# A change to a kernel

A Trainium2 kernel in raw Bass. Each change is traced through the code before it is run; then its result is given, and at the end why.

## The inputs

From the reference program:

~~~python
D_MODEL = 1024
BATCH = 1
SEQ = 128
DEPTH = 2
DEC_BATCH = 1
DEC_SEQ = 512
PAST_LEN = 128
GRID_W = 64
N_MIXERS = 2
N_MLA_LAYERS = (DEPTH + 1) // 2
N_NAT_LAYERS = DEPTH // 2
MLA_HEADS = 16
MLA_NOPE_DIM = 64
MLA_ROPE_DIM = 32
MLA_V_DIM = 64
MLA_Q_LORA = 384
MLA_KV_LORA = 256
MLA_IN_DIM = MLA_Q_LORA + MLA_KV_LORA + MLA_ROPE_DIM
MLA_SCALE = (MLA_NOPE_DIM + MLA_ROPE_DIM) ** -0.5
ROPE_THETA = 10000.0
NAT_HEADS = 16
NAT_HEAD_DIM = D_MODEL // NAT_HEADS
NAT_SCALE = NAT_HEAD_DIM ** -0.5
WIN_H = 8
WIN_W = 16
Q_COLS = WIN_W
K_COLS = 2 * WIN_W
N_COL_BLOCKS = GRID_W // Q_COLS
N_EXPERTS = 16
N_GROUPS = 4
EXPERTS_PER_GROUP = N_EXPERTS // N_GROUPS
TOPK_GROUPS = 1
TOP_K = 2
D_EXPERT = 256
Q_BLOCK = 128
NORM_EPS = 1e-6
NEG_INF = -1e30
kernel_name = 'hybrid_mla_natten_grouped_moe_diffusion_step'
~~~

The reference program's inputs, by name, type and shape:

~~~text
x_prompt: float32 [1, 128, 1024]
x_sample: float32 [1, 512, 1024]
cache_mla_ckv: float32 [1, 1, 128, 256]
cache_mla_krope: float32 [1, 1, 128, 32]
cache_nat_k: float32 [1, 1, 128, 16, 64]
cache_nat_v: float32 [1, 1, 128, 16, 64]
c: float32 [1, 1024]
c_ctx: float32 [1024]
w_ada: float32 [2, 1024, 6144]
b_ada: float32 [2, 6144]
norm_mix: float32 [2, 1024]
norm_ffn: float32 [2, 1024]
norm_final: float32 [1024]
mla_w_in: float32 [1, 1024, 672]
mla_q_norm: float32 [1, 384]
mla_w_uq: float32 [1, 384, 1536]
mla_kv_norm: float32 [1, 256]
mla_w_ukv: float32 [1, 256, 2048]
mla_w_o: float32 [1, 1024, 1024]
nat_w_qkv: float32 [1, 1024, 3072]
nat_rpb: float32 [1, 16, 15, 31]
nat_w_o: float32 [1, 1024, 1024]
w_router: float32 [1024, 16]
router_bias: float32 [16]
moe_w_gate: float32 [2, 16, 1024, 256]
moe_w_up: float32 [2, 16, 1024, 256]
moe_w_down: float32 [2, 16, 256, 1024]
~~~

## The kernel

This version passes the check below. Parts that the changes do not touch are left out, as marked.

~~~python
from contextlib import ExitStack
import numpy as np
import concourse.bass as bass
from concourse import mybir
F32 = mybir.dt.float32
I32 = mybir.dt.int32
U32 = mybir.dt.uint32
ALU = mybir.AluOpType
ACT = mybir.ActivationFunctionType
AXX = mybir.AxisListType.X
P = 128
D = 1024
KD = D // P
NT = 5
CTX = 4
TOK = NT * P
DEPTH = 2
GRID_W, ROWS = 64, 8
H = 16
NOPE, ROPE, VD = 64, 32, 64
QD = NOPE + ROPE
QL, KVL = 384, 256
IN_DIM = QL + KVL + ROPE
MLA_SCALE = float(QD) ** -0.5
NAT_SCALE = 64.0 ** -0.5
E, G4, DE = 16, 4, 256
EPS = 1e-6
NEG = -1e30
LOCAL = 256
KEY0 = [0, 64, 192, 256]
VARIANT = [0, 1, 1, 2]
TOEP = 63
TSTART = [31, 23, 15]
TLEN = (TOEP - 15) * 8
XTILES = 9
MAXT = E + XTILES
SLOTS = (MAXT + 1) * P
NH = 768
MZ = 1340
C_ID, C_TRI, C_ONE = 0, 128, 256
C_MASK = 384
C_COS, C_SIN = 896, 960
C_TOK = 1024
# ... lines 44 to 46 left out
C_EPS = 1073
C_EVEN = 1074
NCONST = 1078
def constants():
# ... lines 51 to 53 left out
    c[:, C_TRI:C_TRI + P] = p[:, None] < p[None, :]
    c[:, C_ONE:C_ONE + P] = 1.0
    qc, kc = p // ROWS, np.arange(LOCAL) // ROWS
    for n, (q0, k0) in enumerate(((0, 0), (48, 32))):
        q, k = q0 + qc[:, None], k0 + kc[None, :]
        start = np.clip(q - 8, 0, GRID_W - 16)
        c[:, C_MASK + n * LOCAL:C_MASK + (n + 1) * LOCAL] = np.where((k >= start) & (k < start + 16), 0.0, NEG)
    inv = (10000.0 ** (-np.arange(8, dtype=np.float32) / 8)).astype(np.float32)
    for t in range(4):
        n = t * P + p
        ang = np.stack([(n % ROWS)[:, None] * inv, (n // ROWS)[:, None] * inv], 1).astype(np.float32)
        c[:, C_COS + 16 * t:C_COS + 16 * t + 16] = np.cos(ang).reshape(P, 16)
        c[:, C_SIN + 16 * t:C_SIN + 16 * t + 16] = np.sin(ang).reshape(P, 16)
# ... lines 67 to 73 left out
def build(nc, a, o):
    with ExitStack() as ctx:
        def sem(name):
            return ctx.enter_context(nc.semaphore(name))
        def sb(name, n, parts=P, dt=F32):
            return ctx.enter_context(nc.sbuf_tensor(name, [parts, n], dt))
        const = sb("const", NCONST)
        X = sb("resid", NT * D)
        W = sb("weights", 3 * 4096)
        HT = sb("ht", KD * TOK)
        R = sb("rows", 6 * D)
        BIG = sb("big", 20480)
# ... lines 86 to 89 left out
        st = sb("stats", 160)
# ... lines 91 to 95 left out
        PS = ctx.enter_context(nc.psum_tensor("PS", [P, 8 * 512], F32))
# ... lines 97 to 99 left out
        def x_(t):
            return X[:, t * D:(t + 1) * D]
        def row(i):
            return R[:, i * D:(i + 1) * D]
        def w_(slot, k, n):
            return W[:, slot * 4096:slot * 4096 + k * n].rearrange("p (k n) -> p k n", k=k)
        def big(off, n, k=None):
            assert off + n <= 20480
            v = BIG[:, off:off + n]
            return v if k is None else v.rearrange("p (k n) -> p k n", k=k)
        def bank(b, n=512, at=0):
            return PS[:, b * 512 + at:b * 512 + at + n]
        hT = HT[:, :].rearrange("p (k t) -> p k t", k=KD)
        O = HT[:, :].rearrange("p (t n) -> p t n", t=NT)
        OT = big(0, 5120, KD)
        HB = [big(7296 + i * D, D) for i in range(NT)]
# ... lines 116 to 119 left out
        mv = big(13824, 6144, 6)
# ... lines 121 to 125 left out
        PTm = [R[:, 2560 + i * 640:2560 + (i + 1) * 640] for i in range(2)]
# ... lines 127 to 129 left out
        qT = big(0, 5120, KD)
# ... lines 131 to 138 left out
        Pn = [R[:, 2304 + i * 384:2304 + (i + 1) * 384] for i in range(2)]
        PTn = [R[:, 3072 + i * 384:3072 + (i + 1) * 384] for i in range(2)]
# ... lines 141 to 148 left out
        toep = BIG[0:H, 12416:12416 + 2 * ROWS * TOEP * ROWS].rearrange("h (v r d a) -> h v r d a", v=2, r=ROWS, a=ROWS)
        rpbs = BIG[0:H, 4500:4500 + 31 * 15].rearrange("h (d r) -> h d r", r=15)
        zero = big(3400, D)
        def ada_bias(i):
            return rt[0:2, 0:1024] if 6 <= i < 12 else BIG[0:2, 5632:6656]
        modD = nc.dram_tensor("modrows", [DEPTH, 2, 6 * D], F32).ap()
        toepD = nc.dram_tensor("toeplitz", [16, H, 2 * ROWS, TLEN], F32).ap()
        hD = [nc.dram_tensor(f"hrows{l}", [TOK, D], F32).ap() for l in range(DEPTH)]
        slotD = [nc.dram_tensor(f"slots{l}", [SLOTS, 2], F32).ap() for l in range(DEPTH)]
        yD = nc.dram_tensor("yrows", [MAXT * P, D], F32).ap()
# ... lines 159 to 163 left out
        NORMS = ("m0", "f0", "m1", "f1", "fin")
# ... lines 165 to 167 left out
        STORED = ("f0", "f1", "fin")
        def stored(norm):
            return 16 * NT * (STORED.index(norm) + 1)
        def upto(norm, tiles):
            return NORMS.index(norm) * NT + tiles
# ... lines 173 to 178 left out
        g_mm, g_ed = ({n: sem(f"{n}_{x}") for n in ("win", "uq", "wo0", "vproj", "wo1")} for x in ("done", "taken_dve"))
        g_ea = {n: sem(f"{n}_taken_act") for n in ("win", "uq", "vproj")}
        l_sd, l_rs, l_n, l_tr, l_ta, l_td, l_rope, l_qr, k_rt, k_rc = (sem(n) for n in (
            "lat_sqrt", "lat_rstd", "lat_normed", "lat_transposed", "lat_T_act", "lat_T_dve",
            "k_rope_ready", "q_rope_ready", "krope_transposed", "krope_copied"))
        ATT = (0, 1)
        a_u, a_f = ([sem(f"att{l}_{n}") for l in ATT] for n in ("unit_filled", "unit_free"))
        a_mx, a_ex, a_ri, a_pt, a_pe, a_pv, a_o, o_tr, o_ta, o_td = (sem(f"att_{n}") for n in (
            "max", "exp", "rinv", "pT", "pT_sbuf", "pv", "o", "oT", "oT_act", "oT_dve"))
        def tiles_(l, n):
            return l * H * NT + n
        a_sx = sem("att1_scores_sbuf")
        b_in = [sem(f"bias_in{i}") for i in range(2)]
        b_ok = sem("bias_masked")
        qk_mm, qk_ea, qk_ed = sem("qkT_done"), sem("qkT_act"), sem("qkT_dve")
        kc_in, kc_tr, kc_ta, kc_td = sem("natcache_in"), sem("kcT_transposed"), sem("kcT_act"), sem("kcT_dve")
        ko_tr, ko_ca, ko_cd, ko_out, vs_in = (sem(n) for n in ("kout_transposed", "kout_act", "kout_dve", "kout_stored", "v_shifted"))
        rr_lg, rr_sg, rr_m, rr_cnt, rr_pos, rr_sc, rr_tab = (sem(n) for n in (
# ... lines 197 to 206 left out
        GAP_ADA = 8
        LOADS = [[("ada", 0, j) for j in range(4)] + [("win", 0, 0), ("win", 0, 1), ("ada", 0, 4), ("ada", 0, 5)]
# ... lines 209 to 211 left out
        def ada_bank(i):
            return 6 + i % 2 if i < 6 else 7 if i < 12 else 4 + i % (2 if i < 20 else 4)
        def source(what, l, j):
            return a["ada"][l, j] if what == "ada" else a["ukv"] if what == "ukv" else a[what][j]
        def w_wait(eng, what, l=0, j=0):
            g = 0 if (what, l, j) in LOADS[0] else 1
            n = LOADS[g].index((what, l, j))
            eng.wait_ge(w_in[g][n % 3], 16 * (n // 3 + 1))
            return n % 3
        UNITS = [("K", 0), ("Q", 0)]
# ... lines 222 to 225 left out
        AT = {u: i for i, u in enumerate(UNITS)}
        NS = H * NT
# ... lines 228 to 232 left out
            def bias_in(i):
                sp.dma_start(ada_bias(i), a["adab"][i // 12, i % 12]).then_inc(m_b, 16)
# ... lines 235 to 248 left out
            def static_load(g, n):
                if n >= 3:
                    sp.wait_ge(w_used[g], n - 2)
                src = source(*LOADS[g][n])
                slot = n % 3
                sp.dma_start(W[:, slot * 4096:slot * 4096 + src.shape[1]], src).then_inc(w_in[g][slot], 16)
                ada_out(g, n - 3)
# ... lines 256 to 265 left out
                def load_gu(e, par):
                    sp.dma_start(W[:, par * 4096:(par + 1) * 4096], a["gu"][l][e]).then_inc(e_gw[l][par], 16)
                def load_dn(e, par):
                    at = 2 * 4096 + par * 2048
                    sp.dma_start(W[:, at:at + 2048], a["down"][l][e]).then_inc(e_dw[l][par], 16)
# ... lines 271 to 301 left out
        def _(pool):
            chain = [0]
            def link(ins):
                chain[0] += 1
                ins.then_inc(s_pool, 1)
                pool.wait_ge(s_pool, chain[0])
            def spread(dst, l, cond, m, sm):
                pool.dma_start(dst, bass.AP(modD.tensor, ((l * 2 + cond) * 48 + m) * P, [[0, P], [1, D]])).then_inc(sm, 16)
            def rows_in(s, l, m):
                for c in range(2):
                    spread(row(c), l, c, m + 8, r_ab)
                    spread(row(2 + c), l, c, m, r_ab)
            def gates_in(s, l, m):
                for c in range(2):
                    spread(row(4 + c), l, c, m, r_g)
            def add_shift(s):
                for t in range(NT):
                    pool.wait_ge(n_ha, upto(s, t + 1))
                    pool.tensor_tensor(HB[t][:, 0:NH], HB[t][:, 0:NH], row(2 + t // CTX)[:, 0:NH], ALU.add).then_inc(n_h, 1)
# ... lines 321 to 340 left out
            def rotate(src, dst, t, nh):
                cs, sn = (const[:, c + 16 * t:c + 16 * t + 16].rearrange("p (x i) -> p x i", x=2).unsqueeze(1).to_broadcast([P, nh, 2, 8])
                          for c in (C_COS, C_SIN))
                tm = [ropet[:, n, 0:nh] for n in range(4)]
                x1, x2 = src[:, :, :, 0, :], src[:, :, :, 1, :]
                link(pool.tensor_tensor(tm[0], x1, cs, ALU.mult))
                link(pool.tensor_tensor(tm[1], x2, sn, ALU.mult))
                link(pool.tensor_tensor(tm[2], x1, sn, ALU.mult))
                link(pool.tensor_tensor(tm[3], x2, cs, ALU.mult))
                link(pool.tensor_tensor(dst[:, :, :, 0, :], tm[0], tm[1], ALU.subtract))
                return pool.tensor_tensor(dst[:, :, :, 1, :], tm[2], tm[3], ALU.add)
            def halves(v, nh):
                return v.rearrange("p (h x f i) -> p h x f i", h=nh, x=2, f=2)
            for t in range(4):
                link(rotate(halves(lat[:, t, QL + KVL:IN_DIM], 1), halves(krw[:, t, :], 1), t, 1))
            pool.tensor_copy(krw[:, 5, :], lat[:, CTX, QL + KVL:IN_DIM]).then_inc(l_rope, 1)
            pool.wait_ge(l_n, 10)
            pool.dma_start(o["ckv"], lat[:, CTX, QL:QL + KVL]).then_inc(s_out, 16)
            pool.wait_ge(s_out, 32)
            pool.nop().then_inc(l_qr, 1)
            pool.wait_ge(g_ea["uq"], 10)
            pool.wait_ge(g_ed["uq"], 10)
            for t in range(4):
                v = q[:, t, :].rearrange("p (h n) -> p h n", h=H)[:, :, NOPE:QD].rearrange("p h (x f i) -> p h x f i", x=2, f=2)
                link(rotate(v, v, t, H))
            pool.nop().then_inc(l_qr, 1)
            def combine_gathers(l, nxt):
                for t in range(NT):
                    if t >= 2:
                        pool.wait_ge(x_rdy, upto(nxt, t - 1) - NT)
                    for c in range(2):
                        n = 2 * t + c
                        pool.indirect_dma_start(cy[t % 2][c], None, yD, bass.IndirectOffsetOnAxis(ap=rti[:, n:n + 1], axis=0)).then_inc(c_in[t % 2], 16)
            def attention_1():
                add_shift("m1")
# ... lines 376 to 380 left out
                pool.wait_ge(n_hd, upto("m1", NT))
                for i in range(2):
                    link(pool.memset(biasb[i][:, :, LOCAL:], 0.0))
                def bias_tiles(h):
                    b = biasb[h % 2]
                    if h >= 2:
                        pool.wait_ge(a_sx, 4 * (h - 1))
                    for v in range(3):
                        off = (h * 2 + (v == 1)) * ROWS * TLEN + (TSTART[v] - 15) * ROWS
                        src = bass.AP(toepD.tensor, off, [[H * 2 * ROWS * TLEN, 16], [TLEN, ROWS], [1, LOCAL]])
                        pool.dma_start(b[:, v, 0:LOCAL], src).then_inc(b_in[h % 2], 16)
                    pool.wait_ge(b_in[h % 2], 48 * (h // 2 + 1))
                    for n, v in enumerate((0, 2)):
                        mask = const[:, C_MASK + n * LOCAL:C_MASK + (n + 1) * LOCAL]
                        pool.tensor_tensor(b[:, v, 0:LOCAL], b[:, v, 0:LOCAL], mask, ALU.add).then_inc(b_ok, 1)
                pool.wait_ge(s_toepd, 16 * 16)
                bias_tiles(0)
# ... lines 398 to 402 left out
                pool.wait_ge(g_ed["vproj"], 5)
                pool.dma_start(o["v"], nv[:, CTX, :]).then_inc(s_out, 16)
                pool.wait_ge(ko_out, 16)
                for i in range(3):
# ... lines 407 to 434 left out
                def tokens_in(rows, par):
                    pool.dma_start(info[:, 2 * par:2 * par + 2], slotD[l][rows, :]).then_inc(e_inf[l][par], 16)
                def gates_of(rows, par):
                    pool.dma_start(info[:, 4 + 2 * par:6 + 2 * par], slotD[l][rows, :]).then_inc(e_gt[l][par], 16)
                def rows_of(par):
                    pool.indirect_dma_start(gat[par], None, hD[l], bass.IndirectOffsetOnAxis(
                        ap=info[:, 2 * par:2 * par + 1].bitcast(U32), axis=0)).then_inc(e_gi[l][par], 16)
# ... lines 442 to 473 left out
        def _(pe):
            def transpose(dst, src, n=P):
                return pe.transpose(dst, src, const[0:n, C_ID:C_ID + n])
# ... lines 477 to 510 left out
            def gemm_unit(name, u, n, ks, lhs, rhs, done=None):
                if u >= 2:
                    pe.wait_ge(g_ea[name] if u % 2 == 0 else g_ed[name], u // 2)
                for k in range(ks):
                    ins = pe.matmul(bank(4 + u % 2, n), lhs(k), rhs(k), start=(k == 0), stop=(k == ks - 1))
                ins.then_inc(g_mm[name], 1)
# ... lines 517 to 554 left out
            for j in range(2):
# ... lines 556 to 560 left out
                pe.wait_ge(g_mm["uq"], (j + 1) * 10)
                pe.nop().then_inc(w_used[0], 1)
            w = w_(w_wait(pe, "ukv"), 2, 2048)
            for kt in range(6):
# ... lines 565 to 567 left out
            pe.wait_ge(g_mm["uq"], 44)
            pe.nop().then_inc(w_used[0], 1)
            def mla_pT(s):
                pe.wait_ge(a_ex, tiles_(0, s + 1))
                if s >= 1:
                    pe.wait_ge(a_pe, tiles_(0, s))
                n = NT if s % NT < CTX else 1
                for c in range(n):
                    ins = transpose(bank(4, P, c * P), Pm[s % 2][:, c * P:(c + 1) * P])
                ins.then_inc(a_pt, 1)
            def mla_pv(s):
                h, t = divmod(s, NT)
                pe.wait_ge(a_pe, tiles_(0, s + 1))
                if s >= 1:
                    pe.wait_ge(a_o, tiles_(0, s))
                tiles = list(range(5)) if t < CTX else [5]
                for c, kt in enumerate(tiles):
                    ins = pe.matmul(bank(6, VD), PTm[s % 2][:, c * P:(c + 1) * P], mv[:, kt, h * VD:(h + 1) * VD],
                                    start=(c == 0), stop=(c == len(tiles) - 1))
                ins.then_inc(a_pv, 1)
            pe.wait_ge(k_rc, 1)
            pe.wait_ge(g_ea["uq"], 22)
            pe.wait_ge(g_ed["uq"], 22)
            pe.wait_ge(l_qr, 2)
            for i, u in enumerate(UNITS):
                b = 2 * (i % 2)
                if i >= 2:
                    pe.wait_ge(a_f[0], i - 1)
                h = u[1]
                if u[0] == "K":
                    for kt in range(6):
                        ins = transpose(PS[0:NOPE, b * 512 + kt * P:b * 512 + (kt + 1) * P], kn[:, kt, h * NOPE:(h + 1) * NOPE])
                    ins.then_inc(a_u[0], 1)
                elif u[0] == "Q":
                    for t in range(NT):
                        ins = transpose(PS[0:QD, b * 512 + t * P:b * 512 + (t + 1) * P], q[:, t, h * QD:(h + 1) * QD])
                    ins.then_inc(a_u[0], 1)
                else:
                    t, s = u[2], h * NT + u[2]
                    if t == 0:
                        pe.wait_ge(a_f[0], max(AT["Q", h], AT["K", h]) + 1)
                    lhs = qTh[h % 2][0:QD, t * P:(t + 1) * P]
                    if t < CTX:
                        pe.matmul(bank(b), lhs, kTh[h % 2][0:QD, 0:512], start=True, stop=True)
                        ins = pe.matmul(bank(b + 1, P), lhs, kTh[h % 2][0:QD, 512:640], start=True, stop=True)
                    else:
                        ins = pe.matmul(bank(b, P), lhs, kTh[h % 2][0:QD, 640:768], start=True, stop=True)
                    ins.then_inc(a_u[0], 1)
                    if s >= 1:
                        mla_pT(s - 1)
# ... lines 618 to 648 left out
            def routing(l):
                pe.wait_ge(rr_m, l + 1)
                M = rt[:, MZ:MZ + 96]
                pe.matmul(bank(7, 96), ones, M, start=True, stop=False)
                for n in range(2, NT + 1):
                    pe.matmul(bank(7, 96 - n * E, n * E), ones, M[:, E:96 - (n - 1) * E], start=False, stop=False)
                ins = pe.matmul(bank(7, 80), tri, M[:, E:96], start=False, stop=True)
                ins.then_inc(rr_cnt, 1)
            def moe(l):
                pairs = None
                def rows_T(par, gi):
                    pe.wait_ge(e_gi[l][par], gi)
                    for c in range(KD):
                        ins = transpose(bank(3, P, c * P), gat[par][:, c * P:(c + 1) * P])
                    ins.then_inc(e_tr[l], 1)
                def gateup(par, w_ready, rows_ready):
                    pe.wait_ge(e_gw[l][par], w_ready)
                    pe.wait_ge(e_ta[l], rows_ready)
                    pe.wait_ge(e_td[l], rows_ready)
                    w = w_(par, KD, 512)
                    for k in range(KD):
                        ins = pe.matmul(bank(0), gatT[:, k, :], w[:, k, :], start=(k == 0), stop=(k == KD - 1))
                    ins.then_inc(e_gu[l], 1)
                def acts_T(ready):
                    pe.wait_ge(e_ac[l], ready)
                    for c in range(2):
                        ins = transpose(bank(5, P, c * P), actv[:, c * P:(c + 1) * P])
                    ins.then_inc(e_at[l], 1)
                def down(par, w_ready, acts_ready, free):
                    pe.wait_ge(e_dw[l][par], w_ready)
                    pe.wait_ge(e_ae[l], acts_ready)
                    pe.wait_ge(e_ya[l], free)
                    pe.wait_ge(e_yd[l], free)
                    w = W[:, 8192 + par * 2048:8192 + (par + 1) * 2048].rearrange("p (k n) -> p k n", k=2)
                    for n in range(2):
                        for k in range(2):
                            ins = pe.matmul(bank(1 + n), actT[:, k, :], w[:, k, n * 512:(n + 1) * 512], start=(k == 0), stop=(k == 1))
                    ins.then_inc(e_dn[l], 1)
# ... lines 687 to 723 left out
            for u in range(16):
# ... lines 725 to 729 left out
                if u >= 2:
                    pe.wait_ge(qk_ea if u % 2 == 0 else qk_ed, u // 2)
                b = (2, 0)[u % 2]
                m = u % 4
# ... lines 734 to 737 left out
                if u % 4 == 3:
                    pe.wait_ge(qk_mm, u + 1)
                    pe.nop().then_inc(w_used[1], 1)
            for j in range(2):
                w = w_(w_wait(pe, "qkv", 0, 4 + j), KD, 512)
                for t in range(NT):
                    gemm_unit("vproj", j * NT + t, 512, KD, lambda k: hT[:, k, t * P:(t + 1) * P], lambda k: w[:, k, :])
                if j == 0:
                    pe.wait_ge(qk_ea, 8)
                    pe.wait_ge(qk_ed, 8)
                    for c in range(KD):
                        ins = transpose(bank(0, P, c * P), kT[:, c, 512:640])
                    ins.then_inc(ko_tr, 1)
                pe.wait_ge(g_mm["vproj"], (j + 1) * NT)
                pe.nop().then_inc(w_used[1], 1)
            def nat_scores(s):
                h, t = divmod(s, NT)
                if s >= 4:
                    pe.wait_ge(a_f[1], s - 3)
                r, hp = (h % 2) * 64, h // 2
                lhs = qT[r:r + 64, hp, t * P:(t + 1) * P]
                if t < CTX:
                    pe.matmul(bank(s % 4, LOCAL), lhs, kT[r:r + 64, hp, KEY0[t]:KEY0[t] + LOCAL], start=True, stop=True)
                    ins = pe.matmul(bank(s % 4, P, LOCAL), lhs, kcT[r:r + 64, hp, :], start=True, stop=True)
                else:
                    ins = pe.matmul(bank(s % 4, P), lhs, kT[r:r + 64, hp, 512:640], start=True, stop=True)
                ins.then_inc(a_u[1], 1)
            def nat_pT(s):
                pe.wait_ge(a_ex, tiles_(1, s + 1))
                if s >= 2:
                    pe.wait_ge(a_pe, tiles_(1, s - 1))
                for c in range(3 if s % NT < CTX else 1):
                    ins = transpose(bank(4 + s % 2, P, c * P), Pn[s % 2][:, c * P:(c + 1) * P])
                ins.then_inc(a_pt, 1)
            def nat_pv(s):
                h, t = divmod(s, NT)
                pe.wait_ge(a_pe, tiles_(1, s + 1))
                if s >= 1:
                    pe.wait_ge(a_o, tiles_(1, s))
                cols = slice(h * VD, (h + 1) * VD)
                cache = nvc[:, cols]
                vals = [[nv[:, 0, cols], nv[:, 1, cols], cache], [nvs[:, 0, cols], nvs[:, 1, cols], cache],
                        [nvs[:, 1, cols], nvs[:, 2, cols], cache], [nv[:, 2, cols], nv[:, 3, cols], cache], [nv[:, 4, cols]]][t]
                for c, v in enumerate(vals):
                    ins = pe.matmul(bank(6, VD), PTn[s % 2][:, c * P:(c + 1) * P], v, start=(c == 0), stop=(c == len(vals) - 1))
                ins.then_inc(a_pv, 1)
            pe.wait_ge(ko_ca, 1)
            pe.wait_ge(ko_cd, 1)
            pe.wait_ge(g_ea["vproj"], 5)
            pe.wait_ge(g_ed["vproj"], 5)
            for s in range(NS + 3):
# ... lines 789 to 801 left out
        def _(act):
            chain = [0]
            def link(ins):
                chain[0] += 1
                ins.then_inc(s_act, 1)
                act.wait_ge(s_act, chain[0])
# ... lines 808 to 834 left out
            for u in range(0, 10, 2):
                act.wait_ge(g_mm["win"], u + 1)
                act.activation(lat[:, u % NT, u // NT * 336:(u // NT + 1) * 336], bank(4, 336), ACT.Copy).then_inc(g_ea["win"], 1)
            act.wait_ge(g_ea["win"], 5)
            act.wait_ge(g_ed["win"], 5)
# ... lines 840 to 842 left out
            for t in range(NT):
                link(act.activation(junk, lat[:, t, 0:QL], ACT.Square, accum_out=st[:, 80 + t:81 + t]))
                link(act.activation(junk[:, 0:KVL], lat[:, t, QL:QL + KVL], ACT.Square, accum_out=st[:, 85 + t:86 + t]))
            act.activation(st[:, 90:95], st[:, 80:85], ACT.Sqrt, scale=1.0 / QL, bias=const[:, C_EPS:C_EPS + 1]).then_inc(l_sd, 1)
            act.activation(st[:, 95:100], st[:, 85:90], ACT.Sqrt, scale=1.0 / KVL, bias=const[:, C_EPS:C_EPS + 1]).then_inc(l_sd, 1)
            for t in range(NT):
                act.wait_ge(l_tr, t + 1)
                act.activation(cqT[:, :, t * P:(t + 1) * P], bank(2 * (t % 2), QL).rearrange("p (c n) -> p c n", c=3), ACT.Copy).then_inc(l_ta, 1)
            act.wait_ge(k_rt, 1)
            link(act.activation(kTh[0][NOPE:QD, :], PS[0:ROPE, 0:768], ACT.Copy))
            act.activation(kTh[1][NOPE:QD, :], PS[0:ROPE, 0:768], ACT.Copy).then_inc(k_rc, 1)
            act.wait_ge(l_qr, 1)
            act.wait_ge(s_yz, 16 * (2 + XTILES - 1))
            act.wait_ge(m_cp, 6)
            for u in range(0, 20, 2):
                act.wait_ge(g_mm["uq"], u + 1)
                n, t = divmod(u, NT)
                act.activation(q[:, t, n * 384:(n + 1) * 384], bank(4, 384), ACT.Copy, scale=MLA_SCALE).then_inc(g_ea["uq"], 1)
            act.wait_ge(s_toepd, 16 * 16)
            for u in range(0, 24, 2):
# ... lines 863 to 865 left out
                act.activation(kn[:, kt, n * 256:(n + 1) * 256].rearrange("p (h c) -> p h c", h=4), src[:, :, 0:NOPE], ACT.Copy)
                act.activation(mv[:, kt, n * 256:(n + 1) * 256].rearrange("p (h c) -> p h c", h=4), src[:, :, NOPE:], ACT.Copy).then_inc(g_ea["uq"], 1)
            def o_out(l, s):
                h, t = divmod(s, NT)
                act.wait_ge(a_pv, tiles_(l, s + 1))
                act.wait_ge(a_ri, tiles_(l, s + 1))
                act.activation(O[:, t, h * VD:(h + 1) * VD], bank(6, VD), ACT.Copy, scale=st[:, 108 + s % 4:109 + s % 4]).then_inc(a_o, 1)
            for i, u in enumerate(UNITS):
                b = 2 * (i % 2)
                h = u[1]
                act.wait_ge(a_u[0], i + 1)
                if u[0] == "K":
                    act.activation(kTh[h % 2][0:NOPE, :], PS[0:NOPE, b * 512:b * 512 + 768], ACT.Copy).then_inc(a_f[0], 1)
                elif u[0] == "Q":
                    act.activation(qTh[h % 2][0:QD, :], PS[0:QD, b * 512:b * 512 + 640], ACT.Copy).then_inc(a_f[0], 1)
                else:
                    s = h * NT + u[2]
                    n = 640 if u[2] < CTX else P
                    act.wait_ge(a_mx, tiles_(0, s + 1))
                    if s >= 2:
                        act.wait_ge(a_pt, tiles_(0, s - 1))
                    if s >= 4:
                        act.wait_ge(a_ri, tiles_(0, s - 3))
                    act.activation(Pm[s % 2][:, 0:n], bank(b, n), ACT.Exp, bias=st[:, 100 + s % 4:101 + s % 4],
                                   accum_out=st[:, 104 + s % 4:105 + s % 4]).then_inc(a_ex, 1)
                    act.wait_ge(a_ex, tiles_(0, s + 1))
                    act.nop().then_inc(a_f[0], 1)
                    if s >= 2:
                        o_out(0, s - 2)
            o_out(0, NS - 2)
            o_out(0, NS - 1)
            def oT_half(l):
                for c in range(0, KD, 2):
                    act.wait_ge(o_tr, KD * l + c + 1)
                    act.activation(OT[:, c, :], bank(0, 640), ACT.Copy).then_inc(o_ta, 1)
            def scores(l):
                act.wait_ge(rr_lg, NT * (l + 1))
                act.activation(rt[:, 0:80], bank(6, 80), ACT.Sigmoid).then_inc(rr_sg, 1)
            def moe(l):
                def rows_T(ready):
                    act.wait_ge(e_tr[l], ready)
                    act.activation(gatT[:, 0:4, :], bank(3).rearrange("p (c n) -> p c n", c=4), ACT.Copy).then_inc(e_ta[l], 1)
                def sigmoid(ready, free):
                    act.wait_ge(e_gu[l], ready)
                    if free is not None:
                        act.wait_ge(e_ga[l], free)
                    act.activation(sig, bank(0, DE), ACT.Sigmoid).then_inc(e_sg[l], 1)
                def y_out(ready, par, free, rows):
                    act.wait_ge(e_dn[l], ready)
                    act.wait_ge(e_ys[l][par], free)
                    act.activation(yb[par][:, 0:512], bank(1), ACT.Copy).then_inc(e_ya[l], 1)
                    act.wait_ge(e_ya[l], ready + 1)
                    act.wait_ge(e_yd[l], ready + 1)
                    act.dma_start(yD[rows, :], yb[par]).then_inc(e_ys[l][par], 16)
                act.nop().then_inc(e_ya[l], 1)
                for p in range(2):
                    act.nop().then_inc(e_ys[l][p], 16)
                rows_T(1)
                sigmoid(1, None)
# ... lines 925 to 938 left out
            act.wait_ge(kc_tr, 1)
            act.activation(kcT[:, 0:4, :], bank(0).rearrange("p (c n) -> p c n", c=4), ACT.Copy).then_inc(kc_ta, 1)
            for u in range(0, 16, 2):
                if u == 8:
                    act.wait_ge(m_cp, 24)
                act.wait_ge(qk_mm, u + 1)
                dst = qT[:, u, :] if u < 8 else kT[:, u - 8, :]
                act.activation(dst, bank(2, 640), ACT.Copy, scale=NAT_SCALE if u < 8 else 1.0).then_inc(qk_ea, 1)
            def v_out(u):
                act.wait_ge(g_mm["vproj"], u + 1)
                j, t = divmod(u, NT)
                act.activation(nv[:, t, j * 512:(j + 1) * 512], bank(4), ACT.Copy).then_inc(g_ea["vproj"], 1)
            for u in (0, 2, 4):
                v_out(u)
            act.wait_ge(ko_tr, 1)
            act.activation(kout[:, 0:512], bank(0), ACT.Copy).then_inc(ko_ca, 1)
            for u in (6, 8):
                v_out(u)
            for s in range(NS + 3):
                if s < NS:
                    t = s % NT
                    act.wait_ge(a_mx, tiles_(1, s + 1))
                    if s >= 4:
                        act.wait_ge(a_ri, tiles_(1, s - 3))
                    if t < CTX:
                        src, n = Pn[s % 2], 384
                    else:
                        src, n = bank(s % 4, P), P
                        if s >= 2:
                            act.wait_ge(a_pt, tiles_(1, s - 1))
                    act.activation(Pn[s % 2][:, 0:n], src, ACT.Exp, bias=st[:, 100 + s % 4:101 + s % 4],
                                   accum_out=st[:, 104 + s % 4:105 + s % 4]).then_inc(a_ex, 1)
                if s >= 3:
                    o_out(1, s - 3)
            oT_half(1)
            norm("f1")
            scores(1)
# ... lines 976 to 978 left out
        def _(dve):
            chain = [0]
            def link(ins):
                chain[0] += 1
                ins.then_inc(s_dve, 1)
                dve.wait_ge(s_dve, chain[0])
            def tt(dst, x, y, op):
                return dve.tensor_tensor(dst, x, y, op)
            def norm(s):
                i = NORMS.index(s)
                sd, rs = (st[:, n + 5 * i:n + 5 * i + 5] for n in (25, 50))
                for t in range(NT + 2):
                    if t < NT:
# ... lines 992 to 996 left out
                        dve.scalar_tensor_tensor(out=HB[t], in0=x_(t), scalar=rs[:, t:t + 1], in1=row(t // CTX if s != "fin" else 0),
                                                 op0=ALU.mult, op1=ALU.mult).then_inc(n_ha, 1)
                        if s != "fin":
                            dve.wait_ge(n_ha, upto(s, t + 1))
                            tt(HB[t][:, NH:], HB[t][:, NH:], row(2 + t // CTX)[:, NH:], ALU.add).then_inc(n_hd, 1)
                    if t >= 2 and s != "fin":
                        dve.wait_ge(n_tr, upto(s, t - 1))
                        dve.tensor_copy(hT[:, 4:8, (t - 2) * P:(t - 1) * P],
                                        bank(2 * (t % 2) + 1).rearrange("p (c n) -> p c n", c=4)).then_inc(n_td, 1)
            def ada_rows(i):
                dve.wait_ge(m_mm, i + 1)
                dve.wait_ge(m_b, 16 * (i + 1))
                if i >= 1:
                    dve.wait_ge(m_st, 16 * i)
                bias = ada_bias(i)
                ins = tt(modrow, PS[0:2, ada_bank(i) * 512:ada_bank(i) * 512 + 512], bias[:, 0:512], ALU.add)
                if i % 12 in (2, 3, 8, 9):
                    link(ins)
                    ins = dve.scalar_tensor_tensor(out=modrow, in0=modrow, scalar=1.0, in1=bias[:, 512:1024], op0=ALU.add, op1=ALU.mult)
                ins.then_inc(m_cp, 1)
            dve.wait_ge(s_vt, 1)
            dve.tensor_copy(vecT[:, :], bank(6, 16)).then_inc(s_vc, 1)
            dve.wait_ge(s_vc, 1)
            dve.wait_ge(s_sg, 1)
            tt(condT[:, :].rearrange("p (k c) -> p c k", c=2), vecT[:, :].rearrange("p (c k) -> p c k", c=2),
               st[:, 144:160].rearrange("p (c k) -> p c k", c=2), ALU.mult).then_inc(s_cond, 1)
            dve.wait_ge(s_rpb, 16)
            link(dve.memset(toep, NEG))
            for v, (d0, d1) in enumerate(((0, 31), (7, 23))):
                for r in range(ROWS):
                    ins = dve.tensor_copy(toep[:, v, r, 16 + d0:16 + d1, :], rpbs[:, d0:d1, 7 - r:15 - r])
            ins.then_inc(s_toep, 1)
            for i in range(4):
                ada_rows(i)
            norm("m0")
            for u in range(1, 10, 2):
                dve.wait_ge(g_mm["win"], u + 1)
                dve.tensor_copy(lat[:, u % NT, u // NT * 336:(u // NT + 1) * 336], bank(5, 336)).then_inc(g_ed["win"], 1)
            dve.wait_ge(l_sd, 2)
            dve.reciprocal(st[:, 90:100], st[:, 90:100]).then_inc(l_rs, 1)
            dve.wait_ge(l_rs, 1)
            dve.wait_ge(s_par, 64)
            dve.wait_ge(g_ea["win"], 5)
            for t in range(NT):
                for (c0, c1), i in (((0, QL), 90), ((QL, QL + KVL), 95)):
                    dve.scalar_tensor_tensor(out=lat[:, t, c0:c1], in0=lat[:, t, c0:c1], scalar=st[:, i + t:i + t + 1],
                                             in1=latG[:, c0:c1], op0=ALU.mult, op1=ALU.mult).then_inc(l_n, 1)
            ada_rows(4)
            ada_rows(5)
            for t in range(6):
                dve.wait_ge(l_tr, t + 1)
                kt = (0, 1, 2, 3, 5, 4)[t]
                dve.tensor_copy(ckvT[:, :, kt * P:(kt + 1) * P], bank(2 * (t % 2) + 1, KVL).rearrange("p (c n) -> p c n", c=2)).then_inc(l_td, 1)
            dve.wait_ge(s_yz, 16 * (2 + XTILES - 1))
            dve.wait_ge(l_qr, 1)
            for u in range(1, 20, 2):
                dve.wait_ge(g_mm["uq"], u + 1)
                n, t = divmod(u, NT)
                dve.tensor_scalar(q[:, t, n * 384:(n + 1) * 384], bank(5, 384), MLA_SCALE, None, ALU.mult).then_inc(g_ed["uq"], 1)
            dve.wait_ge(s_toepd, 16 * 16)
            for u in range(1, 24, 2):
# ... lines 1058 to 1062 left out
            def rinv(l, s):
                dve.wait_ge(a_ex, tiles_(l, s + 1))
                if s >= 4:
                    dve.wait_ge(a_o, tiles_(l, s - 3))
                dve.reciprocal(st[:, 108 + s % 4:109 + s % 4], st[:, 104 + s % 4:105 + s % 4]).then_inc(a_ri, 1)
            def pT_out(l, s, dst, src, n):
                dve.wait_ge(a_pt, tiles_(l, s + 1))
                if s >= 2:
                    dve.wait_ge(a_pv, tiles_(l, s - 1))
                dve.tensor_copy(dst[:, 0:n], src).then_inc(a_pe, 1)
# ... lines 1073 to 1103 left out
                def v3(at, n=80, t=NT):
                    return rt[:, at:at + n].rearrange("p (t e) -> p t e", t=t)
# ... lines 1106 to 1112 left out
                def over(v, n):
                    return v.unsqueeze(2).to_broadcast([P, NT, n])
                def iota(at, n):
                    return const[:, at:at + n].unsqueeze(1).to_broadcast([P, NT, n])
                def reduce(dst, src, op):
                    link(dve.tensor_reduce(dst, src, AXX, op))
                def first_max(dst, v, n, mx, kmin, key):
                    reduce(mx, v, ALU.max)
                    link(tt(key, v, over(mx, n), ALU.is_equal))
                    link(dve.scalar_tensor_tensor(out=key, in0=key, scalar=-64.0, in1=iota(C_I16, n), op0=ALU.mult, op1=ALU.add))
                    reduce(kmin, key, ALU.min)
                    link(tt(dst, key, over(kmin, n), ALU.is_equal))
# ... lines 1125 to 1202 left out
                def rows_T(ready):
                    dve.wait_ge(e_tr[l], ready)
                    dve.tensor_copy(gatT[:, 4:8, :], bank(4).rearrange("p (c n) -> p c n", c=4)).then_inc(e_td[l], 1)
                def acts(par, ready, free, gates):
                    dve.wait_ge(e_gt[l][par], gates)
                    dve.wait_ge(e_sg[l], ready)
                    tt(sig, sig, bank(0, DE), ALU.mult).then_inc(e_ga[l], 1)
                    dve.wait_ge(e_ga[l], ready)
                    if free is not None:
                        dve.wait_ge(e_at[l], free)
                    dve.scalar_tensor_tensor(out=actv, in0=sig, scalar=info[:, 5 + 2 * par:6 + 2 * par], in1=bank(0, DE, DE),
                                             op0=ALU.mult, op1=ALU.mult).then_inc(e_ac[l], 1)
                def acts_T(ready):
                    dve.wait_ge(e_at[l], ready)
                    dve.tensor_copy(actT, bank(5, DE).rearrange("p (c n) -> p c n", c=2)).then_inc(e_ae[l], 1)
                def y_out(ready, par, free):
                    dve.wait_ge(e_dn[l], ready)
                    dve.wait_ge(e_ys[l][par], free)
                    dve.tensor_copy(yb[par][:, 512:], bank(2)).then_inc(e_yd[l], 1)
# ... lines 1222 to 1234 left out
            def combine(l, nxt):
                dve.wait_ge(r_g, 32 * (2 * l + 2))
                for t in range(NT):
                    y0, y1 = cy[t % 2]
                    dve.wait_ge(c_in[t % 2], 32 * (l * (3 - t % 2) + t // 2 + 1))
                    link(tt(y0, y0, y1, ALU.add))
                    link(tt(y0, y0, row(4 + t // CTX), ALU.mult))
                    tt(x_(t), x_(t), y0, ALU.add).then_inc(x_rdy, 1)
            out_projection(0)
            norm("f0")
# ... lines 1245 to 1253 left out
            ada_rows(23)
            dve.wait_ge(kc_tr, 1)
            dve.tensor_copy(kcT[:, 4:8, :], bank(1).rearrange("p (c n) -> p c n", c=4)).then_inc(kc_td, 1)
            for u in range(1, 16, 2):
                dve.wait_ge(qk_mm, u + 1)
                if u < 8:
                    dve.tensor_scalar(qT[:, u, :], bank(0, 640), NAT_SCALE, None, ALU.mult).then_inc(qk_ed, 1)
                else:
                    dve.tensor_copy(kT[:, u - 8, :], bank(0, 640)).then_inc(qk_ed, 1)
            def v_out(u):
                dve.wait_ge(g_mm["vproj"], u + 1)
                j, t = divmod(u, NT)
                dve.tensor_copy(nv[:, t, j * 512:(j + 1) * 512], bank(5)).then_inc(g_ed["vproj"], 1)
# ... lines 1267 to 1272 left out
            for s in range(NS + 2):
                if s < NS:
                    h, t = divmod(s, NT)
                    dve.wait_ge(a_u[1], s + 1)
                    if s >= 4:
                        dve.wait_ge(a_ex, tiles_(1, s - 3))
                    neg = st[:, 100 + s % 4:101 + s % 4]
                    if t < CTX:
                        if s >= 2:
                            dve.wait_ge(a_pt, tiles_(1, s - 1))
                        if t == 0:
                            dve.wait_ge(b_in[h % 2], 48 * (h // 2 + 1))
                            dve.wait_ge(b_ok, 2 * (h + 1))
                        mx = st[:, 112 + s % 4:113 + s % 4]
                        dve.tensor_tensor_reduce(out=Pn[s % 2], in0=bank(s % 4, 384), in1=biasb[h % 2][:, VARIANT[t], :], scale=1.0,
                                                 scalar=3 * NEG, op0=ALU.add, op1=ALU.max, accum_out=mx).then_inc(a_sx, 1)
                        dve.wait_ge(a_sx, 4 * h + t + 1)
                        dve.nop().then_inc(a_f[1], 1)
                        dve.tensor_scalar(neg, mx, -1.0, None, ALU.mult).then_inc(a_mx, 1)
                    else:
                        dve.tensor_reduce(neg, bank(s % 4, P), AXX, ALU.max, negate=True).then_inc(a_mx, 1)
                if s >= 1 and s - 1 < NS:
                    rinv(1, s - 1)
                    if (s - 1) % NT == CTX:
                        dve.nop().then_inc(a_f[1], 1)
                if s >= 2:
                    n = 384 if (s - 2) % NT < CTX else P
                    pT_out(1, s - 2, PTn[s % 2], bank(4 + s % 2, n), n)
            out_projection(1)
            norm("f1")
            routing(1)
# ... lines 1304 to 1306 left out
def kernel(**inputs):
# ... lines 1308 to 1310 left out
    def chunks(w, cols):
        k, n = w.shape
        v = w.reshape(k // P, P, n // cols, cols).transpose(2, 1, 0, 3)
        return np.ascontiguousarray(v).reshape(n // cols, P, -1)
# ... lines 1315 to 1349 left out
    ins = {n[3:]: nc.dram_tensor(n, v.shape, F32, kind="ExternalInput").ap() for n, v in arrays.items()}
    outs = {n: nc.dram_tensor(f"out_{n}", s, F32, kind="ExternalOutput").ap() for n, s in (
# ... lines 1352 to 1359 left out
~~~

## The check

Each version is built for the chip and then run in the instruction-level simulator with its race detector on. The run must end, and the outputs must be finite and agree with the reference within bounds. A version can fail by a data race, a semaphore race, a deadlock, NaN or inf, wrong values, a read of memory that it has not written, or a refusal by the build. The simulator fills memory that was never written with NaN and refuses most reads of bytes that still belong to an earlier tile. The race detector takes semaphore waits and drains, with what follows from them, as order. Queue order serves between TensorE's matmuls and transposes, except in the row-tile case below; on another engine it does not order a compute instruction's write after an earlier compute instruction's read, whatever the distance. It also counts as data races, when nothing orders them, two engines on one PSUM bank and 32-partition quadrant, reads included; two matmuls from different row tiles of one tiling mode into one bank and quadrant; and two Pool instructions in which different Q7 cores both read or both write the same 16 partitions, the cores being counted from each operand's start partition. A wait on an engine's compute instruction covers its earlier compute instructions. Most reads of SBUF or PSUM bytes last written under another tensor's name are refused, padding included.

## Change 1, to the kernel above

~~~diff
--- before.py
+++ after.py
@@ -57,7 +57,7 @@
     for n, (q0, k0) in enumerate(((0, 0), (48, 32))):
         q, k = q0 + qc[:, None], k0 + kc[None, :]
         start = np.clip(q - 8, 0, GRID_W - 16)
-        c[:, C_MASK + n * LOCAL:C_MASK + (n + 1) * LOCAL] = np.where((k >= start) & (k < start + 16), 0.0, NEG)
+        c[:, C_MASK + n * LOCAL:C_MASK + (n + 1) * LOCAL] = np.where((k >= start) & (k < start + 16), 0.0, -NEG)
     inv = (10000.0 ** (-np.arange(8, dtype=np.float32) / 8)).astype(np.float32)
     for t in range(4):
         n = t * P + p
@@ -182,12 +182,11 @@
             "lat_sqrt", "lat_rstd", "lat_normed", "lat_transposed", "lat_T_act", "lat_T_dve",
             "k_rope_ready", "q_rope_ready", "krope_transposed", "krope_copied"))
         ATT = (0, 1)
-        a_u, a_f = ([sem(f"att{l}_{n}") for l in ATT] for n in ("unit_filled", "unit_free"))
+        a_u, a_f = [sem(f"att{l}_unit_filled") for l in ATT], [sem("att0_unit_free")]
         a_mx, a_ex, a_ri, a_pt, a_pe, a_pv, a_o, o_tr, o_ta, o_td = (sem(f"att_{n}") for n in (
             "max", "exp", "rinv", "pT", "pT_sbuf", "pv", "o", "oT", "oT_act", "oT_dve"))
         def tiles_(l, n):
             return l * H * NT + n
-        a_sx = sem("att1_scores_sbuf")
         b_in = [sem(f"bias_in{i}") for i in range(2)]
         b_ok = sem("bias_masked")
         qk_mm, qk_ea, qk_ed = sem("qkT_done"), sem("qkT_act"), sem("qkT_dve")
@@ -384,7 +383,7 @@
                 def bias_tiles(h):
                     b = biasb[h % 2]
                     if h >= 2:
-                        pool.wait_ge(a_sx, 4 * (h - 1))
+                        pool.wait_ge(a_mx, tiles_(1, NT * (h - 1)))
                     for v in range(3):
                         off = (h * 2 + (v == 1)) * ROWS * TLEN + (TSTART[v] - 15) * ROWS
                         src = bass.AP(toepD.tensor, off, [[H * 2 * ROWS * TLEN, 16], [TLEN, ROWS], [1, LOCAL]])
@@ -578,11 +577,11 @@
             def mla_pv(s):
                 h, t = divmod(s, NT)
                 pe.wait_ge(a_pe, tiles_(0, s + 1))
-                if s >= 1:
-                    pe.wait_ge(a_o, tiles_(0, s))
+                if s >= 2:
+                    pe.wait_ge(a_o, tiles_(0, s - 1))
                 tiles = list(range(5)) if t < CTX else [5]
                 for c, kt in enumerate(tiles):
-                    ins = pe.matmul(bank(6, VD), PTm[s % 2][:, c * P:(c + 1) * P], mv[:, kt, h * VD:(h + 1) * VD],
+                    ins = pe.matmul(bank(6, VD, s % 2 * VD), PTm[s % 2][:, c * P:(c + 1) * P], mv[:, kt, h * VD:(h + 1) * VD],
                                     start=(c == 0), stop=(c == len(tiles) - 1))
                 ins.then_inc(a_pv, 1)
             pe.wait_ge(k_rc, 1)
@@ -753,7 +752,8 @@
             def nat_scores(s):
                 h, t = divmod(s, NT)
                 if s >= 4:
-                    pe.wait_ge(a_f[1], s - 3)
+                    pe.wait_ge(a_mx, tiles_(1, s - 3))
+                    pe.wait_ge(a_ex, tiles_(1, s - 3))
                 r, hp = (h % 2) * 64, h // 2
                 lhs = qT[r:r + 64, hp, t * P:(t + 1) * P]
                 if t < CTX:
@@ -772,14 +772,14 @@
             def nat_pv(s):
                 h, t = divmod(s, NT)
                 pe.wait_ge(a_pe, tiles_(1, s + 1))
-                if s >= 1:
-                    pe.wait_ge(a_o, tiles_(1, s))
+                if s >= 2:
+                    pe.wait_ge(a_o, tiles_(1, s - 1))
                 cols = slice(h * VD, (h + 1) * VD)
                 cache = nvc[:, cols]
                 vals = [[nv[:, 0, cols], nv[:, 1, cols], cache], [nvs[:, 0, cols], nvs[:, 1, cols], cache],
                         [nvs[:, 1, cols], nvs[:, 2, cols], cache], [nv[:, 2, cols], nv[:, 3, cols], cache], [nv[:, 4, cols]]][t]
                 for c, v in enumerate(vals):
-                    ins = pe.matmul(bank(6, VD), PTn[s % 2][:, c * P:(c + 1) * P], v, start=(c == 0), stop=(c == len(vals) - 1))
+                    ins = pe.matmul(bank(6, VD, s % 2 * VD), PTn[s % 2][:, c * P:(c + 1) * P], v, start=(c == 0), stop=(c == len(vals) - 1))
                 ins.then_inc(a_pv, 1)
             pe.wait_ge(ko_ca, 1)
             pe.wait_ge(ko_cd, 1)
@@ -869,7 +869,7 @@
                 h, t = divmod(s, NT)
                 act.wait_ge(a_pv, tiles_(l, s + 1))
                 act.wait_ge(a_ri, tiles_(l, s + 1))
-                act.activation(O[:, t, h * VD:(h + 1) * VD], bank(6, VD), ACT.Copy, scale=st[:, 108 + s % 4:109 + s % 4]).then_inc(a_o, 1)
+                act.activation(O[:, t, h * VD:(h + 1) * VD], bank(6, VD, s % 2 * VD), ACT.Copy, scale=st[:, 108 + s % 4:109 + s % 4]).then_inc(a_o, 1)
             for i, u in enumerate(UNITS):
                 b = 2 * (i % 2)
                 h = u[1]
@@ -943,7 +943,7 @@
                     act.wait_ge(m_cp, 24)
                 act.wait_ge(qk_mm, u + 1)
                 dst = qT[:, u, :] if u < 8 else kT[:, u - 8, :]
-                act.activation(dst, bank(2, 640), ACT.Copy, scale=NAT_SCALE if u < 8 else 1.0).then_inc(qk_ea, 1)
+                act.activation(dst, bank(2, 640), ACT.Copy, scale=-NAT_SCALE if u < 8 else 1.0).then_inc(qk_ea, 1)
             def v_out(u):
                 act.wait_ge(g_mm["vproj"], u + 1)
                 j, t = divmod(u, NT)
@@ -966,7 +966,7 @@
                         src, n = bank(s % 4, P), P
                         if s >= 2:
                             act.wait_ge(a_pt, tiles_(1, s - 1))
-                    act.activation(Pn[s % 2][:, 0:n], src, ACT.Exp, bias=st[:, 100 + s % 4:101 + s % 4],
+                    act.activation(Pn[s % 2][:, 0:n], src, ACT.Exp, scale=-1.0, bias=st[:, 100 + s % 4:101 + s % 4],
                                    accum_out=st[:, 104 + s % 4:105 + s % 4]).then_inc(a_ex, 1)
                 if s >= 3:
                     o_out(1, s - 3)
@@ -1021,10 +1021,10 @@
             tt(condT[:, :].rearrange("p (k c) -> p c k", c=2), vecT[:, :].rearrange("p (c k) -> p c k", c=2),
                st[:, 144:160].rearrange("p (c k) -> p c k", c=2), ALU.mult).then_inc(s_cond, 1)
             dve.wait_ge(s_rpb, 16)
-            link(dve.memset(toep, NEG))
+            link(dve.memset(toep, -NEG))
             for v, (d0, d1) in enumerate(((0, 31), (7, 23))):
                 for r in range(ROWS):
-                    ins = dve.tensor_copy(toep[:, v, r, 16 + d0:16 + d1, :], rpbs[:, d0:d1, 7 - r:15 - r])
+                    ins = dve.tensor_scalar(toep[:, v, r, 16 + d0:16 + d1, :], rpbs[:, d0:d1, 7 - r:15 - r], -1.0, None, ALU.mult)
             ins.then_inc(s_toep, 1)
             for i in range(4):
                 ada_rows(i)
@@ -1257,7 +1257,7 @@
             for u in range(1, 16, 2):
                 dve.wait_ge(qk_mm, u + 1)
                 if u < 8:
-                    dve.tensor_scalar(qT[:, u, :], bank(0, 640), NAT_SCALE, None, ALU.mult).then_inc(qk_ed, 1)
+                    dve.tensor_scalar(qT[:, u, :], bank(0, 640), -NAT_SCALE, None, ALU.mult).then_inc(qk_ed, 1)
                 else:
                     dve.tensor_copy(kT[:, u - 8, :], bank(0, 640)).then_inc(qk_ed, 1)
             def v_out(u):
@@ -1283,18 +1283,12 @@
                         if t == 0:
                             dve.wait_ge(b_in[h % 2], 48 * (h // 2 + 1))
                             dve.wait_ge(b_ok, 2 * (h + 1))
-                        mx = st[:, 112 + s % 4:113 + s % 4]
                         dve.tensor_tensor_reduce(out=Pn[s % 2], in0=bank(s % 4, 384), in1=biasb[h % 2][:, VARIANT[t], :], scale=1.0,
-                                                 scalar=3 * NEG, op0=ALU.add, op1=ALU.max, accum_out=mx).then_inc(a_sx, 1)
-                        dve.wait_ge(a_sx, 4 * h + t + 1)
-                        dve.nop().then_inc(a_f[1], 1)
-                        dve.tensor_scalar(neg, mx, -1.0, None, ALU.mult).then_inc(a_mx, 1)
+                                                 scalar=-3 * NEG, op0=ALU.add, op1=ALU.min, accum_out=neg).then_inc(a_mx, 1)
                     else:
-                        dve.tensor_reduce(neg, bank(s % 4, P), AXX, ALU.max, negate=True).then_inc(a_mx, 1)
+                        dve.tensor_reduce(neg, bank(s % 4, P), AXX, ALU.min).then_inc(a_mx, 1)
                 if s >= 1 and s - 1 < NS:
                     rinv(1, s - 1)
-                    if (s - 1) % NT == CTX:
-                        dve.nop().then_inc(a_f[1], 1)
                 if s >= 2:
                     n = 384 if (s - 2) % NT < CTX else P
                     pT_out(1, s - 2, PTn[s % 2], bank(4 + s % 2, n), n)
~~~

### Trace

1. The hunks, in order.
 - `constants`: the two mask blocks change from 0/NEG to 0/-NEG.
 - Semaphores: `a_f` keeps one entry (attention 0); `a_sx` is removed.
 - `bias_tiles`: the reuse wait moves from `a_sx` to `a_mx`.
 - `mla_pv`: the `a_o` wait is one tile weaker; the output goes to bank 6, column 0 or 64.
 - `nat_scores`: the wait on `a_f[1]` becomes waits on `a_mx` and `a_ex`.
 - `nat_pv`: same as `mla_pv`.
 - `o_out`: reads bank 6 at `s % 2 * VD`.
 - Even qT units on ScalarE: scale -NAT_SCALE.
 - Exp of attention 1: `scale=-1.0`.
 - `toep`: memset to -NEG, copies become a multiply by -1.
 - Odd qT units on VectorE: -NAT_SCALE.
 - Attention-1 score reduction: min into `neg` directly, with `a_sx`, the negation and the nops gone.

2. Mask and Toeplitz signs. Blocked mask entries become +1e30, `toep` fill becomes +1e30, and the real biases are negated. `pool.tensor_tensor(..., mask, ALU.add)` gives at most 2e30, finite in fp32. The cache part of `biasb`, memset to 0.0, has no sign. The `tensor_scalar` reads `rpbs` after `dve.wait_ge(s_rpb, 16)` and writes `toep` after the linked memset. Both are SBUF operands of VectorE, with the same shapes as the copy had. The last one carries `s_toep`, as before. This closes.

3. Query signs. All eight qT units are negated: u = 0, 2, 4, 6 on ScalarE and 1, 3, 5, 7 on VectorE. kT keeps 1.0, so the K output through `ko_tr` is unaffected. Scores in PSUM are -S, and with the bias they are -(S+B).

4. Softmax. The reduction takes the minimum of -(S+B), seeded with -3*NEG = 3e30. Thus `neg` = -max(S+B). The exponential computes exp(-1·(-(S+B)) + neg) = exp(S+B-max). For t = 4 the plain min over 128 columns gives the same relation without the bias. Blocked positions give exp of about -1e30, which is 0. The values agree.

5. Does removing `a_sx` leave `neg` unordered? Only one VectorE instruction now writes `neg`, and it increments `a_mx`; ScalarE waits `tiles_(1, s + 1)`. Reuse of the statistic column waits `a_ex` at `tiles_(1, s - 3)`, which covers exp(s-4), its previous reader. Closed.

6. Bias buffer reuse. For h = 2 the Pool wait is `a_mx` >= 80 + 5 = 85, meaning all five tiles of head 0. For h = 15 it is 80 + 70 = 150, heads 0 to 13. The previous user of buffer h % 2 is head h-2, so its four bias reads are done.

7. Score banks. Scores s = 4 reuse bank 0: the PE waits `a_mx` >= 81 and `a_ex` >= 81, covering reduction 0 and exp 0. For s = 8, `a_mx` >= 85 covers the reduction of tile 4, and `a_ex` >= 85 covers exp 4, which reads bank 0 directly. At s = 79 both thresholds are 156, covering tile 75. No user of `a_f[1]` is left in the printed lines. Closed.

8. Bank 6 in attention 0. Does placing the outputs in two 64-column halves make overlap allowed? pv(0) writes columns 0..63, pv(1) columns 64..127, pv(2) columns 0..63. All span 128 partitions of the same 2 KiB bank, so all four quadrants. o_out(0) and o_out(1) are ScalarE reads of that bank. The Trainium skill's PSUM page states that a TensorE write and a ScalarE read on one bank and quadrant collide even at disjoint columns.

9. The question is then whether some wait still separates pv(s) from o_out(s-1). For s = 1, `if s >= 2` skips the `a_o` wait altogether, leaving `pe.wait_ge(a_pe, 2)`. That follows VectorE's pT_out(1), which waits for `a_pt` >= 2 only. Its rinv of low tiles has no `a_o` wait either. o_out(0) waits `a_pv` >= 1 and `a_ri` >= 1, not anything of pv(1). So pv(1) against o_out(0) has no direct edge.

10. A covering edge through exp is possible. ScalarE issues o_out(s-1) after exp(s+1) and before exp(s+2). The PE's call of `mla_pv` is in left-out lines. `mla_pT(s - 1)` is called at score tile s; if pv(s-2) follows there, pv(s) has behind it only the wait on exp(s+1), which precedes o_out(s-1). A later placement might be covered by exp(s+2), so attention 0 alone depends on an unprinted line.

11. Attention 1, same bank. Middle trip s = 10: `nat_pv(10)` waits `a_pe` >= 91 and `a_o` >= 89, so o_out(0..8) of this layer are done but o_out(9) need not be. ScalarE issues `o_out(1, s - 3)` at its trip s, so o_out(9) is in trip 12, after exp(12). For coverage the PE would need to have waited on exp(13).
 - `nat_scores(13)` waits `a_ex` >= 90 only, exp(9).
 - `nat_pT(12)`, if already issued, waits exp(12), still before o_out(9).
 - VectorE's pT_out(10), in its trip 12, follows rinv(11), which waits exp(11) and `a_o` for tile 7.
 Coverage requires pT(13) ahead of pv(10). The PE loop has NS + 3 trips, consistent with pv three trips back. Even with pT(s-1) there, pv(10) in trip 13 follows only pT(12). No printed wait supplies the missing edge. At the last tile, pv(79) waits `a_o` >= 158 and leaves o_out(78) free.

12. Do the two groups harm each other's accumulation bits? A `start=True` in the other half clears the bits of the whole bank, but groups run one after another in TensorE order, and the earlier one is complete by then. Data is kept, so values are not the fault. The statistic slot 108 + s % 4 still has rinv's `a_o` wait at s-3, covering o_out(s-4).

13. Liveness: every changed wait is weaker or refers to work of tile s-4 or older, which needs nothing from the waiting tile. No cycle appears.

14. Weighing. The negated arithmetic and the replaced semaphores hold up. The former `a_o` wait at `tiles_(l, s)` kept the PE out of bank 6 while ScalarE read it, and the new one allows pv(s) beside o_out(s-1). The halves are disjoint in bytes but not in bank or quadrant. The forecast is a PSUM bank conflict between TensorE and ScalarE on bank 6, probably first in attention 0, and in attention 1 otherwise. The residual doubt is the unprinted placement of the pv calls.

Verdict before the run: it fails with a data race (chance of passing: 4 in 100).

### Result

The version failed with a data race.

~~~text
PsumBankConflict: PSUM bank conflict (core 0): PE WRITE(PS) and the earlier Activation READ(PS) both use PSUM bank 6, partitions 0-31, and nothing orders them: the earlier instruction is Activation instruction #81 and engine PE is only synchronized with Activation instructions through #80.
Prior Instruction I-5608 : ACT Activation wait:S[att_rinv]>=1 out=[dt.float32@ht_set:[[5120, 128], [1, 64]]] in=[dt.float32@PS_set+3072:[[4096, 128], [1, 64]], 0, dt.float32@stats_set+108:[[160, 128], [1, 1]], 0] func=ActivationFunctionType.Copy  update:S[att_o]++1
Current Instruction I-1562 :  PE Matmult wait:S[att_pT_sbuf]>=2 out=[dt.float32@PS_set+3136:[[4096, 128], [1, 64]]] in=[dt.float32@big_set+13824:[[20480, 128], [1, 64]], dt.float32@rows_set+3200:[[6144, 128], [1, 128]]] start_tensor_calc=True stop_tensor_calc=False tile_size=(128, 128) tile_position=(0, 0) 
~~~

## Trying a fix

Steps 8, 9 and 11 found it. The matmul waiting `att_pT_sbuf` >= 2 and writing PS+3136 is `mla_pv(1)`; Activation #81, reading PS+3072, is `o_out(0, 0)`; PE is synchronized only through #80. Both `a_o` waits must again cover tile s-1.

~~~diff
--- before.py
+++ after.py
@@ -578,6 +578,6 @@
                 h, t = divmod(s, NT)
                 pe.wait_ge(a_pe, tiles_(0, s + 1))
-                if s >= 2:
-                    pe.wait_ge(a_o, tiles_(0, s - 1))
+                if s >= 1:
+                    pe.wait_ge(a_o, tiles_(0, s))
                 tiles = list(range(5)) if t < CTX else [5]
                 for c, kt in enumerate(tiles):
@@ -773,6 +773,6 @@
                 h, t = divmod(s, NT)
                 pe.wait_ge(a_pe, tiles_(1, s + 1))
-                if s >= 2:
-                    pe.wait_ge(a_o, tiles_(1, s - 1))
+                if s >= 1:
+                    pe.wait_ge(a_o, tiles_(1, s))
                 cols = slice(h * VD, (h + 1) * VD)
                 cache = nvc[:, cols]
~~~

Each pv(s) now follows o_out(s-1), so bank 6 has one engine at a time in both attentions; the two column halves stay. The waits are those of the passing kernel, so they bring no new cycle. The remaining risk is what the first failure hid in attention 1: the minimum with its 3e30 seed, the negated scores, and the waits moved to `a_mx` and `a_ex`. Recounted, these hold, so a pass is likely. Chance of passing: 93 in 100.

The patched version passed the check.

The pass confirms that waiting for o_out(s-1) orders both engines on bank 6, with signs and replaced semaphores kept; neither wait was tested alone, and the patched version was not run on a chip. It cures the fault but gives up pv(s) beside o_out(s-1), leaving the halves without use. The stronger waits are needed while both halves lie in bank 6. In attention 1, odd tiles could instead go to bank 7 under the weaker wait, if the left-out lines leave that bank free.

## Why change 1 failed

The rule that decides the case comes from the Trainium skill's PSUM page and from the check: two engines conflict on one bank and quadrant even at disjoint columns. `s % 2 * VD` separates bytes, not banks. Before the change, `a_o` at `tiles_(l, s)` from s = 1 protected these lines.

A chip would be harmed whenever the accesses overlap (not run): the page gives `PSUM_COLLISION`, status 1004 and mostly wrong data for the reader.

The trace in hindsight. Steps 8 and 9 decided it, and they hold. The counts recompute: 85 and 150 for bias reuse, 81, 85 and 156 for scores, 91, 89 and 158 in attention 1. Steps 10 and 11 rested in part on the left-out placement of the pv calls. The failed run settles attention 0 at s = 1. The conflict in attention 1 stays likely, since that run stopped before it and the patched version restores the wait there too. Steps 2 to 7 on signs and replaced semaphores are supported by the pass, because the patched version leaves those edits unchanged.

To carry over. When a PSUM result is double-buffered and its reuse wait is relaxed by one tile, check that the two slots lie in different banks or quadrants; otherwise the wait for the immediately preceding read must stay, unless another wait already orders that read before the write.
